# A change to a kernel

A Trainium2 kernel in raw Bass for eight cores. Each change is traced through the code before it is run; then its result is given, and at the end why.

## The inputs

From the reference program:

~~~python
D_MODEL = 1024
BATCH = 16
SEQ = 2048
DEPTH = 1
DEC_BATCH = 32
DEC_SEQ = 32
PAST_LEN = 2048
CHUNK = 64
D_MIX = 2 * D_MODEL
W_POOL = D_MIX // 2
W_MLSTM = D_MIX - W_POOL
POOL_WINDOWS = (2, 4, 8, 16)
N_POOL_GROUPS = 4
POOL_GW = W_POOL // N_POOL_GROUPS
POOL_BUF = 15
N_HEADS = 4
HEAD_DIM = W_MLSTM // N_HEADS
EPS = 1e-6
IN_SECTIONS = (W_POOL, W_POOL, W_MLSTM, W_MLSTM, W_MLSTM, W_MLSTM, W_MLSTM, N_HEADS, N_HEADS)
D_IN = 2 * W_POOL + 5 * W_MLSTM + 2 * N_HEADS
def setup_inputs(seed: int = 0) -> dict:
    key = jax.random.key(seed)
    ks = jax.random.split(key, 24)
    nrm = jax.random.normal
    f32 = jnp.float32
    return {
        'x_prompt': nrm(ks[0], (BATCH, SEQ, D_MODEL), f32),
        'x_sample': nrm(ks[1], (DEC_BATCH, DEC_SEQ, D_MODEL), f32),
        'c_prompt': nrm(ks[2], (BATCH, D_MODEL), f32),
        'c_sample': nrm(ks[3], (DEC_BATCH, D_MODEL), f32),
        'state_pool': nrm(ks[4], (DEPTH, DEC_BATCH, POOL_BUF, W_POOL), f32),
        'state_C': 0.1 * nrm(ks[5], (DEPTH, DEC_BATCH, N_HEADS, HEAD_DIM, HEAD_DIM), f32),
        'state_n': 0.1 * nrm(ks[6], (DEPTH, DEC_BATCH, N_HEADS, HEAD_DIM), f32),
        'state_m': nrm(ks[7], (DEPTH, DEC_BATCH, N_HEADS), f32),
        'w_ada': 0.5 * nrm(ks[8], (DEPTH, D_MODEL, 3 * D_MODEL), f32) * D_MODEL ** -0.5,
        'b_ada': 0.01 * nrm(ks[9], (DEPTH, 3 * D_MODEL), f32),
        'g_norm': 1.0 + 0.02 * nrm(ks[10], (DEPTH, D_MODEL), f32),
        'w_in': nrm(ks[11], (DEPTH, D_MODEL, D_IN), f32) * D_MODEL ** -0.5,
        'b_i': 0.1 * nrm(ks[12], (DEPTH, N_HEADS), f32),
        'b_f': jnp.linspace(3.0, 6.0, N_HEADS, dtype=f32)[None, :] + 0.1 * nrm(ks[13], (DEPTH, N_HEADS), f32),
        'w_pool': nrm(ks[14], (DEPTH, N_POOL_GROUPS, POOL_GW, POOL_GW), f32) * POOL_GW ** -0.5,
        'pool_scale': 1.0 + 0.02 * nrm(ks[15], (DEPTH, W_POOL), f32),
        'g_head': 1.0 + 0.02 * nrm(ks[16], (DEPTH, W_MLSTM), f32),
        'w_out': nrm(ks[17], (DEPTH, D_MIX, D_MODEL), f32) * D_MIX ** -0.5,
        'g_final': 1.0 + 0.02 * nrm(ks[18], (D_MODEL,), f32),
    }
~~~

## The kernel

This version passes the check below. Parts that the changes do not touch are left out, as marked.

~~~python
import contextlib
import numpy as np
import concourse.bass as bass
import concourse.mybir as mybir
from concourse.bass_utils import run_bass_kernel_spmd
F32 = mybir.dt.float32
BF16 = mybir.dt.bfloat16
AF = mybir.ActivationFunctionType
ALU = mybir.AluOpType
D = 1024
DIN = 7176
TP = 2048
# ... lines 13 to 15 left out
NT = 512
EPS = 1e-6
NCORES = 8
# ... lines 19 to 21 left out
    def did(self, sem, *event):
        self.count[sem] = self.count.get(sem, 0) + 1
        self.table[event] = (sem, self.count[sem])
        return self.sems(sem), 1
# ... lines 26 to 29 left out
    def over(self, *event):
        sem, value = self.known[event] if self.known else ("plan", 1)
        return self.sems(sem), value
# ... lines 33 to 37 left out
        before = self.uses[k - self.n] if k >= self.n else ()
# ... lines 39 to 41 left out
class Group:
    def __init__(self, col0, n, sample):
        self.col0, self.n, self.sample = col0, n, sample
        self.cols = slice(col0, col0 + n)
        self.npt = n // 128
        self.nseg, self.T = (4, 32) if sample else (1, n)
class Mb:
    def __init__(self, mi):
        self.mi = mi
        self.seq = mi // 2
        self.first = mi % 2 == 0
        self.last = mi % 2 == 1
        self.samples = mi == SAMPLE_BLOCK
        self.groups = [Group(0, NT, False), Group(NT, NT, False)]
        if self.samples:
            self.groups.append(Group(TMB, 4 * TS, True))
        self.ntg = len(self.groups)
        self.ntile = TMB // 128 + (1 if self.samples else 0)
    def row(self, i):
        return self.mi * TMB + i * 128 if i < TMB // 128 else 2 * TP
    def poolo(self, g):
        return ([("poolo", self.mi, g, "prompt")] if self.last else []) + ([("poolo", self.mi, g, "samples")] if self.samples else [])
SAMPLE_BLOCK = 2
SAMPLE_TILE = TMB // 128
MBS = [Mb(mi) for mi in range(4)]
def both(a, b, ra, rb):
    a, b = list(a), list(b)
    out = []
    while a or b:
        out += a[:ra] + b[:rb]
        a, b = a[ra:], b[rb:]
    return out
def spread(a, b):
    a, b = list(a), list(b)
    at = sorted([((k + 0.5) / len(a), 0, k) for k in range(len(a))] + [((k + 0.5) / len(b), 1, k) for k in range(len(b))])
    return [u for _, which, k in at for u in (b if which else a)[k]]
def work_order():
    out = [("pro",)]
    for tg in range(2):
        tiles = range(4 * tg, 4 * tg + 4)
        out += [("xsq", 0, i) for i in tiles] + [("xrs", 0, tg)] + [("xid", 0, i) for i in tiles]
    out += [("ada",), ("hT", 0, 0), ("hT", 0, 1)]
    hn, tr = [], []
    def flush(which):
        was, which[:] = list(which), []
        return was
    def part_in(m, i, tg):
# ... lines 89 to 98 stand in the diff
            pooling = [pooling[0] + pooling[1], [], pooling[2], pooling[3]]
        lead = [("kv", m.mi, i, tg, 0)]
        gr = m.groups[tg]
        if gr.sample:
# ... lines 103 to 115 stand in the diff
                yield [("upd",) + c]
            hn.append(("hn",) + c)
            tr.append(("tr",) + c)
    def part_norm(m, tiles):
        tiles = list(tiles)
        for k, i in enumerate(tiles):
            yield [("xsq", m.mi, i)] + ([("xid", m.mi, tiles[k - 1])] if k else [])
        yield [("xid", m.mi, tiles[-1])]
    for m in MBS:
        nxt = MBS[m.mi + 1] if m.mi + 1 < len(MBS) else None
        steps = [(i, tg) for i in range(4) for tg in range(m.ntg)]
        out.append(("gate", m.mi))
        for k, part in enumerate(part_in(m, *steps[0])):
            out += part
            if k == 0:
                out.append(("gateV", m.mi))
            if k == 2:
                out.append(("gateE", m.mi))
        out += [("gateT", m.mi)] + ([("pro2",), ("ldP", 0, 0), ("ldH", 0, 0), ("ldP", 0, 1), ("ldH", 0, 1)] if m.mi == 0 else []) + [("gbc", m.mi, "prompt")]
        for k, (i, tg) in enumerate(steps[:-1]):
            out += spread(part_dep(m, i, tg), part_in(m, *steps[k + 1]))
            if tg == m.ntg - 1:
                if i < 2:
                    out += [("ldP", m.mi, i + 2), ("ldH", m.mi, i + 2)]
# ... lines 140 to 157 stand in the diff
            norm = list(part_norm(nxt, range(4, 8)))
            if nxt.samples:
                norm += [[("xsq", nxt.mi, SAMPLE_TILE)], [("xid", nxt.mi, SAMPLE_TILE)]]
            out += spread(rest, norm)
            out += [("ldP", nxt.mi, 0), ("ldH", nxt.mi, 1), ("ldP", nxt.mi, 1), ("hT", nxt.mi, 1)] + ([("hT", nxt.mi, 2)] if nxt.samples else [])
        else:
            out += [u for part in rest for u in part]
    return out
UNITS = work_order()
CHUNKS = [u[1:] for u in UNITS if u[0] == "num"]
NUM = {c: k for k, c in enumerate(CHUNKS)}
HSTEPS = [(m.mi, i, tg) for m in MBS for i in range(4) for tg in range(m.ntg)]
def last_step(mi, back=0):
    return [st for st in HSTEPS if st[0] == mi][-1 - back]
def chunk_before(c, by):
    k = NUM[c] - by
    return CHUNKS[k] if k >= 0 else None
PAR = {step: k % 2 for k, step in enumerate(HSTEPS)}
def step_before(mi, i, tg):
    k = HSTEPS.index((mi, i, tg)) - 2
    return HSTEPS[k] if k >= 0 else None
def program(nc, st, known):
# ... lines 180 to 188 left out
    x_d = din("x", [NTOK, D])
    c_d = din("c", [6, D])
    sp_d = din("st_pool", [4, 15, D])
# ... lines 192 to 194 left out
    wada_d = din("w_ada", [D, 3 * D])
    vec_d = din("vecs", [6, D])
    win_d = din("w_in", [D, DIN])
# ... lines 198 to 200 left out
    wout_d = din("w_out", [2 * D, D])
    gfin_d = din("g_final", [1, D])
# ... lines 203 to 205 left out
    y_o = dout("y", [NTOK, D])
    pool_o = dout("pool_o", [6, 15, D])
# ... lines 208 to 212 left out
    scrG = nc.dram_tensor("scrG", [6, D], F32).ap()
# ... lines 214 to 223 left out
    gfin = sb("gfin", [128, D])
# ... lines 225 to 245 left out
    gm = two("gm", [128, 2, NT], BF16)
# ... lines 247 to 249 left out
    yv = two("yv", [128, D])
    yo = two("yo", [128, D])
# ... lines 252 to 257 left out
    hn = two("hn", [128, 256], BF16)
    stt = two("stt", [128, 16])
    xs = [xpT[p][:].rearrange("p a b -> p (a b)") for p in range(2)]
    ss = two("ss", [128, 4])
    xsn = two("xsn", [128, D])
    ssx = sb("ssx", [128, 3, 9])
    gate_bc = sb("gate_bc", [128, D])
# ... lines 265 to 267 left out
    stepb = [[b[:].rearrange("p a b -> p (a b)") for b in (qT[p], kT[p], gm[p], szp[p])] for p in range(2)]
# ... lines 269 to 272 left out
    def xbuf(mi, i):
        if mi == 0:
            return [xsn[0], xsn[1], yv[0], yv[1], yo[0], yo[1], gate_bc][i][:] if i < 7 else xs[0][:, 0:D]
# ... lines 276 to 280 left out
    did, dma, over = T.did, T.dma, T.over
    ring = Ring(4)
    block = st.enter_context(nc.Block())
    def gate_rows(m, part):
        if part == "samples":
            return [pstage[k // 2][0:4, k % 2 * 128:(k % 2 + 1) * 128] for k in range(4)]
        return yv[0][0:4, 0:TMB], yo[0][0:4, 0:TMB], gate_bc[0:4, 0:TMB], xsn[1][0:4, 0:TMB]
# ... lines 288 to 296 left out
    def dl_row(part):
        return sm4[0:4, 24:32] if part == "prompt" else sm4[0:4, 36:40]
    def last_even(mi):
        return (MBS[mi].ntile - 1) // 2 * 2
    def parts_of(m):
        return ["prompt", "samples"] if m.samples else ["prompt"]
    def chunk(c):
        mi, h, tg, j = c
# ... lines 305 to 308 left out
        mi, h, tg, j = c
# ... lines 310 to 319 left out
    def last_of_slot(mi, g):
        m = MBS[mi]
        after = m.poolo(g)
        return ("full",) + after[-1] if after else ("full", "zp", mi, g, m.ntg - 1, 1)
    def last_kv(mi, h):
        m = MBS[mi]
        return ("full", "kv", mi, h, m.ntg - 1, m.groups[-1].npt - 1)
    @block.tensor
    def _(pe):
# ... lines 329 to 364 left out
                b = take(("hT", mi, tg, q), ("hT", mi, tg, q))
                ps = banks[b][:].bitcast(BF16)
                for f in range(2):
                    for t in range(4):
                        ins = pe.transpose(out=ps[:, f * 512 + t * 128:f * 512 + (t + 1) * 128], in_=xh(tg * 4 + t)[:, (2 * q + f) * 128:(2 * q + f + 1) * 128], identity=identb[:])
                ins.then_inc(*did("pe_ring", "full", "hT", mi, tg, q))
        def pro2():
            mod(2)
            pe.wait_ge(*over("mod", 2))
            for half in range(2):
                b = take(("grow", half), ("grow", half))
                for fcl in range(4):
                    ins = pe.matmul(banks[b][0:6, fcl * 128:(fcl + 1) * 128], lhsT=modT[:, 16 + half * 4 + fcl, :], rhs=identf[:], start=True, stop=True)
                ins.then_inc(*did("pe_grow", "growT", half))
            pe.wait_ge(*over("stp"))
            b = take(("halos",), ("halos",))
            for fc in range(8):
                ins = pe.matmul(banks[b][:, fc * 60:(fc + 1) * 60], lhsT=xsn[0][0:60, fc * 128:(fc + 1) * 128], rhs=identf[0:60, 0:60], start=True, stop=True)
            ins.then_inc(*did("pe_ring", "full", "halos"))
        def fin(mi, i):
            for nh in (1, 0):
                b = take(("fin", mi, i, nh), ("yg", mi, i, nh))
                if nh == 1:
                    pe.wait_ge(*over("tr", mi, 3, i // 4, i % 4))
                if i == 0 and nh == 0:
                    for s in range(2):
                        for blk in range(2):
                            pe.wait_ge(*over("wA", mi, s, blk))
                if i == 0 and nh == 1:
                    pe.wait_ge(*over("wB", mi))
                for ec in range(16):
                    rhs = pslot[ec // 8][:, ec % 8, :] if nh == 0 else wo1[mi % 2][:, ec, :]
                    ins = pe.matmul(banks[b][:, 0:512], lhsT=ycatT[:, ec, i * 128:(i + 1) * 128], rhs=rhs, start=ec == 0, stop=ec == 15)
                ins.then_inc(*did("pe_ring", "full", "fin", mi, i, nh))
        def gate(m):
            mi = m.mi
            if mi == 0:
                pe.wait_ge(*over("wg"))
            for tg, gr in enumerate(m.groups):
                for q in (2, 3) if tg < 2 else (0,):
                    pe.wait_ge(*over("hT", mi, tg, q))
                for name, col in (("gi", 0), ("gf", 4)):
                    b = take((name, mi, tg), (name, mi, tg))
                    for kc in range(8):
                        ins = pe.matmul(banks[b][0:4, 0:gr.n], lhsT=wg[:, kc, col:col + 4], rhs=hT[:, kc, gr.cols], start=kc == 0, stop=kc == 7)
                    ins.then_inc(*did("pe_ring", "full", name, mi, tg))
        def gateT(m):
# ... lines 412 to 416 left out
            else:
                pe.wait_ge(*over("hn", *[c for c in CHUNKS if c[0] == mi - 1 and NUM[c] % 2 == 0][-1]))
            ndl = 12 if m.samples else 8
# ... lines 420 to 423 left out
            for ti in range(m.ntile):
                rb, rsp, rGn, rN = gate_rows(m, "samples" if ti == SAMPLE_TILE else "prompt")
# ... lines 426 to 434 left out
        def poolo(m, g, part):
            use = ("poolo", m.mi, g, part)
            cols = slice(TMB, TMB + 128) if part == "samples" else slice(TMB - 15, TMB)
# ... lines 438 to 441 left out
        def mix(m, g, tg, dcl):
            use = ("mix", m.mi, g, tg, dcl)
# ... lines 444 to 451 left out
        def kv(c):
            m, ti, cols, lc, cc = chunk(c)
            mi, h, tg, j = c
            b = take(("kv",) + c, ("PT",) + c, ("va",) + c)
# ... lines 456 to 467 left out
            ins.then_inc(*did("pe_ring", "full", "kv", *c))
        def num(c):
            m, ti, cols, lc, cc = chunk(c)
            par, p, sample = PAR[c[:3]], chunk_before(c, 1), ti == SAMPLE_TILE
            pe.wait_ge(*over("va", *c))
            if not sample:
# ... lines 474 to 481 left out
            if p2:
                pe.wait_ge(*over("hn", *p2))
# ... lines 484 to 486 left out
            if sample:
# ... lines 488 to 490 left out
                ins.then_inc(*did("pe_num", "num", *c))
# ... lines 492 to 494 left out
            ins.then_inc(*did("pe_num", "num", *c))
# ... lines 496 to 503 left out
        def tr(c):
            m, ti, cols, lc, cc = chunk(c)
            b = take(("tr",) + c, ("tr",) + c)
            ps = banks[b][:].bitcast(BF16)
            pe.wait_ge(*over("hn", *c))
            for dcl in range(2):
                ins = pe.transpose(out=ps[:, dcl * 128:(dcl + 1) * 128], in_=hn[cc][:, dcl * 128:(dcl + 1) * 128], identity=identb[:])
            ins.then_inc(*did("pe_ring", "full", "tr", *c))
        for what, *a in UNITS:
# ... lines 513 to 523 left out
            elif what == "fin":
                fin(*a)
# ... lines 526 to 529 left out
            elif what in ("xp", "zp"):
# ... lines 531 to 540 left out
            elif what == "mix":
                mix(m, *a[1:])
            elif what == "poolo":
                poolo(m, *a[1:])
            elif what == "kv":
                kv(tuple(a))
            elif what == "num":
                num(tuple(a))
            elif what == "upds":
                upds(*a)
            elif what == "tr":
                tr(tuple(a))
    @block.scalar
    def _(act):
        def xsq(mi, i):
            act.wait_ge(*over("x", mi, i))
            if mi and i == SAMPLE_TILE:
                act.wait_ge(*over("gm", *last_step(mi - 1)))
            elif mi:
                st = last_step(mi - 1, 1 - i // 4)
                end = MBS[mi - 1].groups[st[2]].npt - 1
                act.wait_ge(*[over("num", *st, end), over("num", *st, end), over("tr", *st, end), over("mix", *st, 1)][i % 4])
            act.activation(out=xh(i), in_=xbuf(mi, i), func=AF.Square, accum_out=ssx[:, 0, i:i + 1]).then_inc(*did("act_sq", "sq", mi, i))
# ... lines 564 to 567 left out
        def hTe(mi, tg):
            if mi == 0 and tg == 0:
                act.wait_ge(*over("A"))
            if mi and tg < 2:
                act.wait_ge(*over("full", "kv", mi - 1, 3, tg, 3))
# ... lines 573 to 579 left out
        def gate(m):
            mi = m.mi
            if mi:
                act.wait_ge(*over("yo", mi - 1, MBS[mi - 1].ntile - 1))
                act.wait_ge(*over("yst", mi - 1, last_even(mi - 1)))
            if mi == 0:
                act.wait_ge(*over("nbias"))
            if m.samples:
# ... lines 588 to 590 left out
            for tg, gr in enumerate(m.groups):
                rb, rsp, rGn, rN = gate_rows(m, "samples" if gr.sample else "prompt")
                cs = slice(0, 128) if gr.sample else gr.cols
                act.wait_ge(*over("full", "gi", mi, tg))
                act.activation(out=rb[:, cs], in_=banks[ring.bank[("gi", mi, tg)]][0:4, 0:gr.n], func=AF.Identity, bias=sm4[0:4, 0:1]).then_inc(*did("act_gate", "gi", mi, tg))
                act.wait_ge(*over("full", "gf", mi, tg))
                act.activation(out=rsp[:, cs], in_=banks[ring.bank[("gf", mi, tg)]][0:4, 0:gr.n], func=AF.Exp, scale=-1.0, bias=sm4[0:4, 2:3]).then_inc(*did("act_gate", "gf", mi, tg))
            act.wait_ge(*over("gf", mi, m.ntg - 1))
            for part in parts_of(m):
                rb, rsp, rGn, rN = gate_rows(m, part)
                act.activation(out=rsp, in_=rsp, func=AF.Ln, bias=1.0).then_inc(*did("act_gate", "ln", mi, part))
        def gateE(m):
            mi = m.mi
            for part in parts_of(m):
                rb, rsp, rGn, rN = gate_rows(m, part)
                act.wait_ge(*over("rwL", mi, part))
                act.activation(out=rsp, in_=rsp, func=AF.Exp)
                act.wait_ge(*over("rfl", mi, part))
                act.activation(out=rGn, in_=rGn, func=AF.Exp, scale=2.0).then_inc(*did("act_gate", "efl", mi, part))
                act.wait_ge(*over("dLr", mi, part))
                dLr = dl_row(part)
                act.activation(out=dLr, in_=dLr, func=AF.Exp).then_inc(*did("act_gate", "edL", mi, part))
        def zp(m, g, tg, f):
            mi = m.mi
            p, n = step_before(mi, g, tg), m.groups[tg].n
            if p and f == 0:
# ... lines 617 to 622 stand in the diff
            if what == "o" and f == 0 and HSTEPS.index((mi, h, tg)):
                act.wait_ge(*over("gm", *HSTEPS[HSTEPS.index((mi, h, tg)) - 1]))
            elif p and f == 0:
                end = MBS[p[0]].groups[p[2]].npt - 1
                if what == "k":
                    act.wait_ge(*over("num", *p, end))
                elif what == "z":
                    act.wait_ge(*over("tr", *p, end))
            act.wait_ge(*over("full", what, mi, h, tg, f))
            src = banks[ring.bank[(what, mi, h, tg, f)]][:, 0:n]
            if what == "k":
                act.activation(out=kT[par][:, f, 0:n], in_=src, func=AF.Identity, scale=0.0625).then_inc(*did("act_k", "k", mi, h, tg, f))
            elif what == "o":
                act.activation(out=so[:, f, 0:n], in_=src, func=AF.Sigmoid).then_inc(*did("act_o", "o", mi, h, tg, f))
            else:
                act.activation(out=gm[par][:, f, 0:n], in_=src, func=AF.Silu).then_inc(*did("act_z", "z", mi, h, tg, f))
        def poolo(m, g, part):
            use = ("poolo", m.mi, g, part)
            k, M = POOLO.index(use), 128 if part == "samples" else 15
            act.wait_ge(*over("full", *use))
            if part == "samples" and g == 0:
# ... lines 644 to 647 left out
        def kv(c):
# ... lines 649 to 655 left out
            act.activation(out=vaug[cc][:, 0:256], in_=banks[ring.bank[("kv",) + c]][:, 0:256], func=AF.Identity).then_inc(*did("act_va", "va", *c))
        def cb(c):
# ... lines 658 to 660 left out
            if p:
                act.wait_ge(*over("num", *p))
            if ti == SAMPLE_TILE:
                act.wait_ge(*over("full", "mix", c[0], c[1], 1, 1))
                act.wait_ge(*over("full", "mix", c[0], c[1], 2, 1))
                for j in range(4):
                    act.wait_ge(*over("ldC", c[1], j))
                    for dc in range(2):
                        ins = act.activation(out=Cbf_s(j, dc), in_=Cs[:, j, dc, :], func=AF.Identity, scale=dLbc[:, c[1], 8 + j:9 + j])
            else:
                act.wait_ge(*over(*state_ready(c)))
                ins = act.activation(out=Cbf[:], in_=Call[:, c[1]], func=AF.Identity, scale=dLbc[:, c[1], ti:ti + 1])
            ins.then_inc(*did("act_cb", "cb", *c))
        for what, *a in UNITS:
            m = MBS[a[0]] if a else None
            if what == "pro":
                act.wait_ge(*over("c"))
                act.activation(out=xs[0][0:6, 0:D], in_=xs[0][0:6, 0:D], func=AF.Silu).then_inc(*did("act_pro", "silu"))
            elif what == "xsq":
                xsq(*a)
            elif what == "xrs":
                of = slice(a[1] * 4, a[1] * 4 + 4)
                act.wait_ge(*over("var0", a[1]))
                act.activation(out=ssx[:, 1, of], in_=ssx[:, 1, of], func=AF.Sqrt).then_inc(*did("act_rs", "std0", a[1]))
            elif what == "xid":
# ... lines 686 to 691 stand in the diff
                gateE(m)
            elif what == "zp":
                zp(m, *a[1:])
            elif what in ("k", "o", "z"):
                koz(what, m, *a[1:])
            elif what == "poolo":
                poolo(m, *a[1:])
            elif what == "kv":
                kv(tuple(a))
            elif what == "cb":
                cb(tuple(a))
    @block.vector
    def _(dve):
        def pro():
            dve.wait_ge(*over("ident"))
            dve.tensor_copy(out=identb[:], in_=identf[:]).then_inc(*did("dve_pro", "identb"))
            dve.memset(sm4[0:4, 60:61], 1.0)
            dve.memset(maskS[:], 0.0).then_inc(*did("dve_pro", "maskS0"))
            dve.wait_ge(*over("mask"))
            dve.wait_ge(*over("maskS0"))
# ... lines 712 to 716 left out
            dve.tensor_scalar(out=sm4[0:4, 2:3], in0=sm4[0:4, 1:2], scalar1=-1.0, scalar2=None, op0=ALU.mult).then_inc(*did("dve_pro", "nbias"))
# ... lines 718 to 724 left out
        def mod(j):
            dve.wait_ge(*over("adaread", j))
            dve.tensor_tensor(out=modT[:, j * 8:(j + 1) * 8, :], in0=banks[ring.bank[("mod", j)]][:, 0:48].rearrange("p (a b) -> p a b", b=6),
                              in1=vecT[:, :, 3 + j:4 + j].to_broadcast([128, 8, 6]), op=ALU.add).then_inc(*did("dve_pro", "mod", j))
        def ada():
# ... lines 730 to 732 left out
            dve.tensor_scalar(out=Amod[:], in0=modT[:, 8:16, :], scalar1=1.0, scalar2=None, op0=ALU.add).then_inc(*did("dve_pro", "A1"))
            dve.wait_ge(*over("A1"))
            dve.tensor_tensor(out=Amod[:], in0=Amod[:], in1=vecT[:, :, 0:1].to_broadcast([128, 8, 6]), op=ALU.mult).then_inc(*did("dve_pro", "A"))
            dve.wait_ge(*over("A"))
        def hTe(mi, tg):
            if tg == 2:
# ... lines 739 to 741 left out
                dve.tensor_tensor(out=half, in0=ps, in1=Amod[:, :, 2:6].unsqueeze(3).to_broadcast([128, 8, 4, 32]), op=ALU.mult).then_inc(*did("dve_hT", "hTs"))
                dve.wait_ge(*over("hTs"))
                dve.tensor_tensor(out=hT[:, :, TMB:TMB + 128].rearrange("p f (j t) -> p f j t", j=4), in0=half,
                                  in1=modT[:, 0:8, 2:6].unsqueeze(3).to_broadcast([128, 8, 4, 32]), op=ALU.add).then_inc(*did("dve_hT", "hT", mi, tg, 0))
                return
            if mi:
                dve.wait_ge(*over("full", "kv", mi - 1, 3, tg, 3))
            for q in (1, 3):
                ps = banks[ring.bank[("hT", mi, tg, q)]][:].bitcast(BF16)
                dve.wait_ge(*over("full", "hT", mi, tg, q))
                for f in range(2):
                    fc, seq = 2 * q + f, MBS[mi].seq
                    ins = dve.tensor_scalar(out=hT[:, fc, tg * 512:(tg + 1) * 512], in0=ps[:, f * 512:(f + 1) * 512], scalar1=Amod[:, fc, seq:seq + 1], scalar2=modT[:, fc, seq:seq + 1],
                                            op0=ALU.mult, op1=ALU.add)
                ins.then_inc(*did("dve_hT", "hT", mi, tg, q))
        def xrs(tg):
            of = slice(tg * 4, tg * 4 + 4)
            dve.wait_ge(*over("sq", 0, tg * 4 + 3))
            dve.tensor_scalar(out=ssx[:, 1, of], in0=ssx[:, 0, of], scalar1=1.0 / D, scalar2=EPS, op0=ALU.mult, op1=ALU.add).then_inc(*did("dve_rs", "var0", tg))
            dve.wait_ge(*over("std0", tg))
            dve.reciprocal(out=ssx[:, 2, of], in_=ssx[:, 1, of]).then_inc(*did("dve_rs", "rstd0", tg))
        def pro2():
            mod(2)
            for half in range(2):
                dve.wait_ge(*over("growT", half))
                dve.tensor_copy(out=xsn[0][64:70, half * 512:(half + 1) * 512], in_=banks[ring.bank[("grow", half)]][0:6, 0:512]).then_inc(*did("dve_pro", "grow", half))
            dve.wait_ge(*over("full", "halos"))
# ... lines 769 to 776 stand in the diff
                    dve.wait_ge(*over("gate", mi, "prompt" if i == 0 else "samples"))
                dve.tensor_tensor(out=yv[s][:, nh * 512:(nh + 1) * 512], in0=banks[ring.bank[("fin", mi, i, nh)]][:, 0:512],
                                  in1=gate_bc[:, nh * 512:(nh + 1) * 512], op=ALU.mult).then_inc(*did("dve_yg", "yg", mi, i, nh))
# ... lines 780 to 794 stand in the diff
            dve.scalar_tensor_tensor(out=yo[s][:], in0=yv[s][:], scalar=ss[s][:, 2:3], in1=gfin[:], op0=ALU.mult, op1=ALU.mult).then_inc(*did("dve_yo", "yo", mi, i))
        def gate(m, part):
            mi, sample = m.mi, part == "samples"
            rb, rsp, rGn, rN = gate_rows(m, part)
            L, nch = (32, 4) if sample else (128, 8)
            n = L * nch
            def by_chunk(a):
                return a.rearrange("p (c l) -> p c l", l=L)
            dve.wait_ge(*over("ln", mi, part))
            for c0, t in [(j * 32, 32) for j in range(4)] if sample else [(0, TMB)]:
                ins = dve.tensor_tensor_scan(out=rGn[:, c0:c0 + t], data0=rsp[:, c0:c0 + t], data1=rsp[:, c0:c0 + t],
                                             initial=0.0 if sample or m.first else sm4[0:4, 3:4], op0=ALU.add, op1=ALU.max)
            ins.then_inc(*did("dve_gate", "Gn", mi, part))
            dve.wait_ge(*over("Gn", mi, part))
            dve.tensor_tensor(out=rb, in0=rb, in1=rGn, op=ALU.add).then_inc(*did("dve_gate", "rb", mi, part))
            dve.wait_ge(*over("rb", mi, part))
            if sample:
                dve.wait_ge(*over("m0"))
                for j in range(4):
                    of = slice(j * 32, (j + 1) * 32)
                    ins = dve.tensor_tensor_scan(out=rN[:, of], data0=rb[:, of], data1=rb[:, of], initial=sm4[0:4, 8 + j:9 + j], op0=ALU.max, op1=ALU.max)
# ... lines 816 to 820 left out
            if sample:
                dve.tensor_tensor(out=sm4[0:4, 40:44], in0=Rv, in1=Gv, op=ALU.subtract).then_inc(*did("dve_mends", "mend", mi, part))
            elif m.last:
                dve.tensor_tensor(out=sm4[0:4, 44 + m.seq:45 + m.seq], in0=rN[:, n - 1:n], in1=rGn[:, n - 1:n], op=ALU.subtract).then_inc(*did("dve_mend", "mend", mi, part))
            dLr = dl_row(part)
            Rp = sm4[0:4, 8:12] if sample else sm4[0:4, 16:24]
            if not sample:
# ... lines 828 to 833 left out
                if not m.last:
# ... lines 835 to 838 left out
            dve.wait_ge(*(over("mend", mi, part) if sample or m.last else over("carry", mi)))
            dve.tensor_tensor(out=by_chunk(rGn), in0=by_chunk(rGn), in1=Rbc, op=ALU.subtract).then_inc(*did("dve_gate", "rfl", mi, part))
            dve.tensor_tensor(out=dLr, in0=Rp, in1=Rv, op=ALU.subtract).then_inc(*did("dve_gate", "dLr", mi, part))
        def gateE(m):
            mi = m.mi
            for part in parts_of(m):
                at, nch = (8, 4) if part == "samples" else (0, 8)
                dve.wait_ge(*over("edL", mi, part))
                dve.tensor_tensor(out=Xd[0:4, :, at:at + nch], in0=dl_row(part).unsqueeze(1).to_broadcast([4, 4, nch]),
                                  in1=identf[0:4, 0:4].unsqueeze(2).to_broadcast([4, 4, nch]), op=ALU.mult).then_inc(*did("dve_gate", "Xd", mi, part))
        def gateT(m):
# ... lines 850 to 853 left out
            nw, ndl = m.ntile * 4, 12 if m.samples else 8
            dve.tensor_copy(out=dLbc[:, :, 0:ndl], in_=banks[4][:, 128:176].rearrange("p (a b) -> p a b", b=12)[:, :, 0:ndl])
            dve.tensor_copy(out=wLT[:, 0:nw], in_=banks[4][:, 0:nw])
            dve.tensor_scalar(out=fl2T[:, 0:nw], in0=banks[4][:, 64:64 + nw], scalar1=EPS, scalar2=None, op0=ALU.mult).then_inc(*did("dve_gate", "gc", mi))
        def halo_in(m, g, tg):
# ... lines 859 to 868 left out
            for f in range(2):
                E = ext(gr, par, f)
                if gr.sample:
# ... lines 872 to 883 left out
        def win(m, g, tg, f):
# ... lines 885 to 887 left out
            bufs = win_bufs(gr, g, yv if f == 0 else yo)
# ... lines 889 to 892 left out
            else:
                if mi == 0 and g == 0 and tg == 0:
                    dve.wait_ge(*over("xid", 0, 7))
                if mi and g == 0 and tg == 0:
                    pm = MBS[mi - 1]
                    dve.wait_ge(*over("yst", mi - 1, pm.ntile - 1))
                    dve.wait_ge(*over("yst", mi - 1, pm.ntile - 2))
                dve.wait_ge(*over("xp", mi, g, tg, 1))
                for k in range(steps):
# ... lines 902 to 904 left out
                    dve.tensor_tensor(out=bufs[k % 2][:, :, lo:total], in0=cur[:, :, lo:total], in1=cur[:, :, lo - step:total - step], op=ALU.add).then_inc(*did("dve_wadd", "wadd", mi, g, tg, k))
# ... lines 906 to 909 left out
            if p:
                dve.wait_ge(*over("full", "mix", *p, 1))
            if tg == 0 and SAMPLE_BLOCK in (mi, mi - 1):
                before = (mi, g - 1) if g else (mi - 1, 3)
                if before[0] == SAMPLE_BLOCK:
                    dve.wait_ge(*over("num", *before, 2, 0))
            edge = m.first and tg == 0
            ins = dve.scalar_tensor_tensor(out=seg(gr, pooledT[par][:, f, 0:gr.n]), in0=cur[:, :, 15:total], scalar=1.0 / w, in1=E[:, :, 15:total], op0=ALU.mult, op1=ALU.subtract)
            if edge:
# ... lines 919 to 921 left out
                dve.tensor_tensor(out=oth[:, 0, 0:w - 1], in0=cur[:, 0, 15:15 + w - 1], in1=invc[:, 0:w - 1], op=ALU.mult).then_inc(*did("dve_edge", "edge", mi, g, f))
# ... lines 923 to 925 left out
            if not m.last and tg == 1:
                dve.tensor_copy(out=halo[:, 2 * g + f, :], in_=E[:, 0, gr.T:gr.T + 15]).then_inc(*did("dve_hsave", "halosave", mi, g, f))
        def mix(m, g, tg, dcl):
            mi, use, gr = m.mi, ("mix", m.mi, g, tg, dcl), m.groups[tg]
            if mi and g == 0 and tg == 0 and dcl == 0:
                dve.wait_ge(*over("full", "fin", mi - 1, MBS[mi - 1].ntile - 1, 0))
            dve.wait_ge(*over("full", *use))
            dve.wait_ge(*over("zp", mi, g, tg, dcl))
            dve.scalar_tensor_tensor(out=ycatT[:, 2 * g + dcl, gr.cols], in0=banks[ring.bank[use]][:, 0:gr.n], scalar=vecT[:, 2 * g + dcl, 1:2],
                                     in1=szp[PAR[use[1:4]]][:, dcl, 0:gr.n], op0=ALU.mult, op1=ALU.mult).then_inc(*did("dve_mix", *use))
# ... lines 936 to 940 left out
        def q(m, h, tg, f):
            use, n = ("q", m.mi, h, tg, f), m.groups[tg].n
            p = step_before(m.mi, h, tg)
            if p and f == 0:
                dve.wait_ge(*over("num", *p, MBS[p[0]].groups[p[2]].npt - 1))
            dve.wait_ge(*over("full", *use))
            dve.tensor_copy(out=qT[PAR[(m.mi, h, tg)]][:, f, 0:n], in_=banks[ring.bank[use]][:, 0:n]).then_inc(*did("dve_q", *use))
        def kv(c):
# ... lines 949 to 952 left out
            dve.wait_ge(*over("full", "kv", *c))
            if NUM[c] == 0 or CHUNKS[NUM[c] - 1][0] != c[0]:
                dve.wait_ge(*over("gc", c[0]))
            dve.tensor_scalar(out=kw[cc][:], in0=banks[ring.bank[("kv",) + c]][:].bitcast(BF16)[:, 512:768],
                              scalar1=wLT[:, at:at + 1], scalar2=None, op0=ALU.mult).then_inc(*did("dve_kw", "kw", *c))
        def S(c):
            m, ti, cols, lc, cc = chunk(c)
            p2, at = chunk_before(c, 2), ti * 4 + c[1]
            if p2:
                dve.wait_ge(*over("num", *p2))
# ... lines 963 to 966 left out
            dve.scalar_tensor_tensor(out=PT[cc][:], in0=banks[ring.bank[("kv",) + c]][:, 384:512], scalar=wLT[:, at:at + 1], in1=(maskS if ti == SAMPLE_TILE else maskT)[:],
                                     op0=ALU.mult, op1=ALU.mult).then_inc(*did("dve_PT", "PT", *c))
        def hnorm(c):
# ... lines 970 to 972 left out
            if p2:
                dve.wait_ge(*over("full", "tr", *p2))
            dve.wait_ge(*over("pow", *c))
            dve.tensor_scalar(out=hn[cc][:], in0=banks[4 + cc][:, 0:256], scalar1=t[:, 6:7], scalar2=t[:, 12:13], op0=ALU.subtract, op1=ALU.mult).then_inc(*did("dve_hn", "hn", *c))
        def tr(c):
            m, ti, cols, lc, cc = chunk(c)
            mi, h, tg, j = c
            dve.wait_ge(*over("full", "tr", *c))
            if j == 0:
                dve.wait_ge(*over("gm", mi, h, tg))
            ps = banks[ring.bank[("tr",) + c]][:].bitcast(BF16)
            for dcl in range(2):
                ins = dve.scalar_tensor_tensor(out=ycatT[:, 8 + 2 * h + dcl, cols], in0=ps[:, dcl * 128:(dcl + 1) * 128], scalar=vecT[:, 2 * h + dcl, 2:3],
                                               in1=gm[PAR[c[:3]]][:, dcl, lc], op0=ALU.mult, op1=ALU.mult)
            ins.then_inc(*did("dve_tr", "tr", *c))
        def upds(mi, h, j):
# ... lines 989 to 991 left out
            ins = dve.scalar_tensor_tensor(out=Cs[:, j], in0=Cs[:, j], scalar=dLbc[:, h, 8 + j:9 + j], in1=kvb[:, :, 0:257], op0=ALU.mult, op1=ALU.add)
            ins.then_inc(*(did("dve_C", "Csj", mi, h, j) if j < 3 else did("dve_C", "C", *c)))
        def upd(c):
            m, ti, cols, lc, cc = chunk(c)
            h, t, at = c[1], stt[cc], ti * 4 + c[1]
            if ti < SAMPLE_TILE:
# ... lines 998 to 1000 left out
                dve.scalar_tensor_tensor(out=Call[:, h], in0=Call[:, h], scalar=dLbc[:, h, ti:ti + 1], in1=kvb[:, :, 0:257], op0=ALU.mult, op1=ALU.add).then_inc(*did("dve_C", "C", *c))
            dve.wait_ge(*over("num", *c))
# ... lines 1003 to 1005 left out
            dve.tensor_scalar(out=t[:, 8:9], in0=banks[4 + cc][:, 256:257], scalar1=EPS ** 0.5, scalar2=None, op0=ALU.mult).then_inc(*did("dve_st", "st1", *c))
            dve.wait_ge(*over("st1", *c))
            dve.scalar_tensor_tensor(out=t[:, 9:10], in0=t[:, 8:9], scalar=t[:, 8:9], in1=fl2T[:, at:at + 1], op0=ALU.mult, op1=ALU.max).then_inc(*did("dve_st", "st2", *c))
            dve.wait_ge(*over("st2", *c))
            dve.tensor_tensor(out=t[:, 11:12], in0=t[:, 9:10], in1=t[:, 7:8], op=ALU.add).then_inc(*did("dve_st", "st4", *c))
        for what, *a in UNITS:
# ... lines 1012 to 1022 left out
            elif what == "fin":
                fin(m, a[1])
            elif what == "tail":
                tail(m, a[1])
# ... lines 1027 to 1039 left out
            elif what == "mix":
                mix(m, *a[1:])
# ... lines 1042 to 1045 left out
            elif what == "kv":
                kv(tuple(a))
                S(tuple(a))
            elif what == "hn":
                hnorm(tuple(a))
            elif what == "tr":
                tr(tuple(a))
            elif what == "upds":
                upds(*a)
            elif what == "upd":
                upd(tuple(a))
    @block.gpsimd
    def _(pool):
# ... lines 1059 to 1092 left out
        def ldWA(s):
# ... lines 1094 to 1098 left out
        def win(m, g, tg):
# ... lines 1100 to 1102 left out
            bufs = win_bufs(gr, g, yv)
            if g == 0 and tg == 0:
                pool.wait_ge(*(over("yo", mi - 1, MBS[mi - 1].ntile - 1) if mi else over("xid", 0, 7)))
# ... lines 1106 to 1110 left out
            for k in range(g + 1):
                step, lo = 2 ** k, 2 ** (k + 1) - 1
                ins = pool.tensor_tensor(out=bufs[k % 2][:, :, lo:total], in0=cur[:, :, lo:total], in1=cur[:, :, lo - step:total - step], op=ALU.add)
# ... lines 1114 to 1118 left out
        for what, *a in UNITS:
# ... lines 1120 to 1125 left out
            elif what == "ldH":
                if a != [0, 0]:
                    ldH(*a)
            elif what == "ldWA" and a[0] == 0:
                ldWA(a[1])
            elif what == "ldWB" and a[0] == 0:
                pool.wait_ge(*over(*last_kv(0, 2)))
                pool.wait_ge(*over("scH", 2))
                pool.dma_start(out=wo1[0], in_=wout_d[:, 512:1024].rearrange("(kc p) n -> p kc n", p=128)).then_inc(*dma("ld_WB", "wB", 0))
            elif what == "xsq" and a[0]:
                mi, i = a
                pool.wait_ge(*over("sq", mi, i))
                pool.tensor_scalar(out=ssx[:, 1, i:i + 1], in0=ssx[:, 0, i:i + 1], scalar1=1.0 / D, scalar2=EPS, op0=ALU.mult, op1=ALU.add).then_inc(*did("pool_n", "varn", mi, i))
                pool.wait_ge(*over("varn", mi, i))
                pool.tensor_tensor(out=ssx[:, 2, i:i + 1], in0=ssx[:, 1, i:i + 1], in1=mhalf[:, 0:1], op=ALU.pow).then_inc(*did("pool_rn", "rstdn", mi, i))
            elif what in ("fin", "tail"):
                mi, i = a
                if what == "fin":
                    i -= 1
                if i >= 0:
# ... lines 1146 to 1151 stand in the diff
                win(m, a[1], a[2])
            elif what == "gm":
                mi, h, tg = a
                pool.wait_ge(*over("o", mi, h, tg, 1))
                pool.wait_ge(*over("z", mi, h, tg, 1))
                par, n = PAR[(mi, h, tg)], m.groups[tg].n
                pool.tensor_tensor(out=gm[par][:, :, 0:n], in0=gm[par][:, :, 0:n], in1=so[:, :, 0:n], op=ALU.mult).then_inc(*did("pool_gm", "gm", mi, h, tg))
            elif what == "upd":
                c = tuple(a)
                t = stt[NUM[c] % 2]
                pool.wait_ge(*over("st4", *c))
                pool.tensor_tensor(out=t[:, 12:13], in0=t[:, 11:12], in1=mhalf[:, 0:1], op=ALU.pow).then_inc(*did("pool_pow", "pow", *c))
    @block.sync
    def _(sp):
        stores = {}
        def store(out, in_, sem_name, *event, **kw):
            stores[sem_name] = event
            sp.dma_start(out=out, in_=in_, **kw).then_inc(*dma(sem_name, *event))
        def pro():
            sp.dma_start(out=xs[0][0:6, 0:D], in_=c_d).then_inc(*dma("xs0", "c"))
            sp.dma_start(out=identf[:], in_=ident_d).then_inc(*dma("ld_ident", "ident"))
            sp.dma_start(out=xs[1][0:6, 0:D], in_=vec_d).then_inc(*dma("xs1", "vec"))
# ... lines 1174 to 1179 left out
            sp.dma_start(out=gfin[:], in_=gfin_d.to_broadcast([128, D])).then_inc(*dma("ld_gfin", "gfin"))
# ... lines 1181 to 1188 left out
        def gbc(m, part):
            if m.mi == 0:
                sp.wait_ge(*over("scG"))
            elif part == "prompt":
                sp.wait_ge(*over("yg", m.mi - 1, MBS[m.mi - 1].ntile - 1, 0))
            sp.wait_ge(*(over("gT", m.mi) if part == "prompt" else over("yg", m.mi, SAMPLE_TILE - 1, 0)))
            if part == "prompt":
                sp.dma_start(out=gate_bc[:], in_=scrG[m.seq:m.seq + 1, :].to_broadcast([128, D])).then_inc(*dma("gate", "gate", m.mi, part))
                return
            for j in range(4):
                sp.dma_start(out=gate_bc[j * 32:(j + 1) * 32, :], in_=scrG[2 + j:3 + j, :].to_broadcast([32, D])).then_inc(*dma("gate", "gate", m.mi, part))
        def xld(mi, i):
            if mi:
                if i >= 2:
                    sp.wait_ge(*over("xid", mi, i - 2))
                else:
# ... lines 1205 to 1209 left out
                    elif MBS[mi - 1].samples:
# ... lines 1211 to 1214 left out
        def fin(m, i):
            mi = m.mi
            if 0 < i and i + 1 < m.ntile:
                xres(mi, i + 1)
            if i:
                tail(m, i - 1)
        def xres(mi, k):
            m = MBS[mi]
            if k >= 2:
                sp.wait_ge(*over("res", mi, k - 2))
            else:
# ... lines 1226 to 1229 left out
                if not m.last:
                    sp.wait_ge(*over("halosave", mi, 3, 1))
            sp.dma_start(out=xs[k % 2][:, 0:D], in_=x_d[m.row(k):m.row(k) + 128, :]).then_inc(*dma("xs%d" % (k % 2), "xs", mi, k))
        def tail(m, i):
            sp.wait_ge(*over("yo", m.mi, i))
            store(y_o[m.row(i):m.row(i) + 128, :], yo[i % 2][:], "o_y%d" % (i % 2), "yst", m.mi, i)
        def ldP(mi, g):
# ... lines 1237 to 1244 left out
            else:
                sp.wait_ge(*over("full", "fin", mi - 1, MBS[mi - 1].ntile - 1, 0))
# ... lines 1247 to 1253 left out
        def ldH(mi, h):
# ... lines 1255 to 1266 left out
            else:
                sp.wait_ge(*over("full", "fin", mi - 1, MBS[mi - 1].ntile - 1, 0))
# ... lines 1269 to 1275 left out
        def ldWA(mi, s):
# ... lines 1277 to 1311 left out
        def upd(c):
            m, ti, cols, lc, cc = chunk(c)
            mi, h = c[:2]
            if m.last and ti == 7:
                sp.wait_ge(*over("C", *c))
                store_C(m.seq, h, Call[:, h], "o_C%d" % h, ("Cst", mi, h))
        for what, *a in UNITS:
# ... lines 1319 to 1329 left out
            elif what == "xres":
                xres(*a)
            elif what == "fin":
                fin(m, a[1])
            elif what == "tail":
                tail(m, a[1])
# ... lines 1336 to 1339 left out
            elif what == "ldWA":
                ldWA(*a)
# ... lines 1342 to 1347 left out
            elif what == "gate":
                if m.last:
                    sp.wait_ge(*over("mend", m.mi, "prompt"))
                    store(m_o[m.seq:m.seq + 1, :].rearrange("o h -> h o"), sm4[0:4, 44 + m.seq:45 + m.seq], "o_m%d" % m.seq, "mst", m.mi, allow_slow_non_contiguous=True)
                if m.samples:
                    sp.wait_ge(*over("mend", m.mi, "samples"))
                    store(m_o[2:6, :].rearrange("o h -> h o"), sm4[0:4, 40:44], "o_ms", "mst_s", m.mi, allow_slow_non_contiguous=True)
            elif what == "poolo":
                mi, g, part = a
                k = POOLO.index(("poolo", mi, g, part))
                sp.wait_ge(*over("po", mi, g, part))
                if part == "prompt":
# ... lines 1360 to 1365 left out
            elif what == "upd":
                upd(tuple(a))
# ... lines 1368 to 1372 left out
POOLO = [u for u in UNITS if u[0] == "poolo"]
# ... lines 1374 to 1388 left out
def make_in_maps(x_prompt, x_sample, c_prompt, c_sample, state_pool, state_C, state_n, state_m,
# ... lines 1390 to 1392 left out
    vecs = f(np.stack([np.asarray(g_norm)[0], np.asarray(pool_scale)[0], np.asarray(g_head)[0],
                       np.asarray(b_ada)[0, 0:D], np.asarray(b_ada)[0, D:2 * D], np.asarray(b_ada)[0, 2 * D:3 * D]], axis=0))
    shared = {
        "w_ada": f(np.asarray(w_ada)[0]), "vecs": vecs, "w_in": f(np.asarray(w_in)[0]),
        "b_i": f(np.asarray(b_i)[0].reshape(4, 1)), "b_f": f(np.asarray(b_f)[0].reshape(4, 1)),
        "w_pool": f(np.asarray(w_pool)[0]), "w_out": f(np.asarray(w_out)[0]), "g_final": f(np.asarray(g_final).reshape(1, D)),
# ... lines 1399 to 1402 left out
    for c in range(NCORES):
        m = dict(shared)
        m["x"] = f(np.concatenate([xp[2 * c].reshape(TP, D), xp[2 * c + 1].reshape(TP, D), xsm[4 * c:4 * c + 4].reshape(4 * TS, D)], axis=0))
# ... lines 1406 to 1412 left out
def kernel(**inputs):
# ... lines 1414 to 1417 left out
    res = run_bass_kernel_spmd(nc, in_maps, core_ids=list(range(NCORES)))
    R_ = res.results
    y_prompt = np.zeros((16, TP, D), np.float32)
    y_sample = np.zeros((32, TS, D), np.float32)
    pp = np.zeros((1, 16, 15, D), np.float32); pc = np.zeros((1, 16, 4, 256, 256), np.float32)
    pn = np.zeros((1, 16, 4, 256), np.float32); pm = np.zeros((1, 16, 4), np.float32)
    sp_ = np.zeros((1, 32, 15, D), np.float32); sc = np.zeros((1, 32, 4, 256, 256), np.float32)
    sn = np.zeros((1, 32, 4, 256), np.float32); sm = np.zeros((1, 32, 4), np.float32)
    for c in range(NCORES):
# ... lines 1427 to 1430 left out
        y_sample[4 * c:4 * c + 4] = y[2 * TP:].reshape(4, TS, D)
# ... lines 1432 to 1436 left out
~~~

## The check

Each version is built for the chip and then run in the instruction-level simulator with its race detector on. The run must end, and the outputs must be finite and agree with the reference within bounds. A version can fail by a data race, a semaphore race, a deadlock, NaN or inf, wrong values, a read of memory that it has not written, or a refusal by the build. The simulator fills memory that was never written with NaN and refuses most reads of bytes that still belong to an earlier tile.

## Change 1, to the kernel above

~~~diff
--- before.py
+++ after.py
@@ -89,10 +89,11 @@
         yield [("halo", m.mi, i, tg), ("xp", m.mi, i, tg, 0)]
         yield [("xp", m.mi, i, tg, 1)]
         yield [("zp", m.mi, i, tg, 0), ("wsum", m.mi, i, tg)]
-        yield [("zp", m.mi, i, tg, 1)]
+        yield [("zp", m.mi, i, tg, 1)] + ([("poolo", m.mi, i, "prompt")] if m.last and (i, tg) == (3, 1) else [])
         yield ([("C0", m.mi, i)] if tg == 0 else [("Cs", m.mi, i)] if m.groups[tg].sample else []) + [("q", m.mi, i, tg, 0)]
+        early = (i, tg) == (3, 1) and not m.samples
         for k, name in enumerate(["q", "k", "k", "o", "o", "z", "z"]):
-            yield [(name, m.mi, i, tg, (k + 1) % 2)] + ([("gm", m.mi, i, tg)] if k == 6 else [])
+            yield ([("ldWA", m.mi, 1)] if early and k == 0 else []) + [(name, m.mi, i, tg, (k + 1) % 2)] + ([("gm", m.mi, i, tg)] if k == 6 else [])
     def part_dep(m, i, tg):
         pooling = [[("win", m.mi, i, tg, 0)], [("win", m.mi, i, tg, 1)], [("mix", m.mi, i, tg, 0)], [("mix", m.mi, i, tg, 1)]]
         if (i, tg) == (3, m.ntg - 1):
@@ -103,13 +104,13 @@
             yield [("poolo", m.mi, i, "samples")] + pooling[0]
             for part in pooling[1:]:
                 yield part
-        if m.last and tg == 1:
+        if m.last and tg == 1 and i < 3:
             lead = [("poolo", m.mi, i, "prompt")] + lead
         for j in range(gr.npt):
             c = (m.mi, i, tg, j)
             yield lead + flush(hn) + [("cb",) + c] + (pooling[j] if gr.npt == 4 else [])
             lead = []
-            yield ([("kv", m.mi, i, tg, j + 1)] if j + 1 < gr.npt else []) + [("num",) + c] + flush(tr) + ([] if gr.sample else [("upd",) + c])
+            yield ([("kv", m.mi, i, tg, j + 1)] if j + 1 < gr.npt else []) + [("num",) + c] + (flush(tr) if (i, tg, j) != (3, 1, 3) or gr.sample else []) + ([] if gr.sample else [("upd",) + c])
             if gr.sample:
                 for sj in range(4):
                     yield [("upds", m.mi, i, sj)]
@@ -140,18 +141,18 @@
                 else:
                     out += [("xin", m.mi + 1)] if nxt else []
                     out += [("ldWA", m.mi, 0), ("ldWB", m.mi)]
-        out += [("xres", m.mi, 0), ("ldWA", m.mi, 1), ("xres", m.mi, 1)]
+        out += [("xres", m.mi, 0)] + ([("ldWA", m.mi, 1)] if m.samples else []) + [("xres", m.mi, 1)]
         dep = list(part_dep(m, *steps[-1]))
-        lead, dep = dep[:2], dep[2:]
+        lead, dep = dep[:2], dep[2:] + [flush(hn)]
         out += [u for part in lead for u in part]
         if nxt:
             out += spread(dep, both(part_norm(nxt, range(4)), [[("fin", m.mi, i)] for i in range(4)], 1, 1))
         else:
             out += spread(dep, [[("fin", m.mi, i)] for i in range(4)])
-        out += flush(hn) + flush(tr)
         rest = [[("fin", m.mi, i)] for i in range(4, 8)]
         if m.samples:
             rest += [[("gbc", m.mi, "samples"), ("fin", m.mi, SAMPLE_TILE)]]
+        rest[0] += flush(tr)
         rest[-1] += [("tail", m.mi, m.ntile - 1)]
         if nxt:
             out += [("ldH", nxt.mi, 0), ("hT", nxt.mi, 0)]
@@ -617,6 +618,12 @@
                 act.wait_ge(*over("mix", *p, 1))
             act.wait_ge(*over("full", "zp", mi, g, tg, f))
             act.activation(out=szp[PAR[(mi, g, tg)]][:, f, 0:n], in_=banks[ring.bank[("zp", mi, g, tg, f)]][:, 0:n], func=AF.Silu).then_inc(*did("act_zp", "zp", mi, g, tg, f))
+        def square(m, i):
+            s = i % 2
+            act.wait_ge(*over("res", m.mi, i))
+            if i >= 2:
+                act.wait_ge(*over("yst", m.mi, i - 2))
+            act.activation(out=yo[s][:], in_=yv[s][:], func=AF.Square, accum_out=ss[s][:, 0:1]).then_inc(*did("act_ss", "ss", m.mi, i))
         def koz(what, m, h, tg, f):
             mi = m.mi
             p, par, n = step_before(mi, h, tg), PAR[(mi, h, tg)], m.groups[tg].n
@@ -686,6 +693,10 @@
                 xid(*a)
             elif what == "hT":
                 hTe(*a)
+            elif what == "fin" and a[1]:
+                square(m, a[1] - 1)
+            elif what == "tail":
+                square(m, a[1])
             elif what == "gate":
                 gate(m)
             elif what == "gateE":
@@ -769,8 +780,8 @@
             dve.tensor_copy(out=halos[:], in_=banks[ring.bank[("halos",)]][:, 0:480].rearrange("p (a b c) -> p a b c", a=8, b=4)).then_inc(*did("dve_pro", "halos"))
         def fin(m, i):
             mi, s = m.mi, i % 2
-            if i:
-                tail(m, i - 1)
+            if i >= 2:
+                dve.wait_ge(*over("yo", mi, i - 2))
             for nh in (1, 0):
                 dve.wait_ge(*over("full", "fin", mi, i, nh))
                 if nh == 1 and i in (0, SAMPLE_TILE):
@@ -780,15 +791,10 @@
             dve.wait_ge(*over("yg", mi, i, 0))
             dve.wait_ge(*over("xs", mi, i))
             dve.tensor_tensor(out=yv[s][:], in0=yv[s][:], in1=xs[s][:, 0:D], op=ALU.add).then_inc(*did("dve_res", "res", mi, i))
-            dve.wait_ge(*over("res", mi, i))
-            if i >= 2:
-                dve.wait_ge(*over("yst", mi, i - 2))
-            dve.scalar_tensor_tensor(out=yo[s][:], in0=yv[s][:], scalar=1.0, in1=yv[s][:], op0=ALU.mult, op1=ALU.mult,
-                                     accum_out=ss[s][:, 0:1]).then_inc(*did("dve_ss", "ss", mi, i))
+            if i:
+                tail(m, i - 1)
         def tail(m, i):
             mi, s = m.mi, i % 2
-            dve.wait_ge(*over("ss", mi, i))
-            dve.tensor_scalar(out=ss[s][:, 1:2], in0=ss[s][:, 0:1], scalar1=1.0 / D, scalar2=EPS, op0=ALU.mult, op1=ALU.add).then_inc(*did("dve_ss", "var", mi, i))
             dve.wait_ge(*over("rstd", mi, i))
             if mi == 0 and i == 0:
                 dve.wait_ge(*over("gfin"))
@@ -1146,6 +1152,8 @@
                     t = ss[i % 2]
                     if mi == 0 and i == 0:
                         pool.wait_ge(*over("mhalf"))
+                    pool.wait_ge(*over("ss", mi, i))
+                    pool.tensor_scalar(out=t[:, 1:2], in0=t[:, 0:1], scalar1=1.0 / D, scalar2=EPS, op0=ALU.mult, op1=ALU.add).then_inc(*did("pool_v", "var", mi, i))
                     pool.wait_ge(*over("var", mi, i))
                     pool.tensor_tensor(out=t[:, 2:3], in0=t[:, 1:2], in1=mhalf[:, 0:1], op=ALU.pow).then_inc(*did("pool_r", "rstd", mi, i))
             elif what == "wsum":
~~~

### Trace

**Step 1. Hunks, in order.**
1. `part_in`: `poolo(mi,3,"prompt")` joins the `zp(3,1,1)` part in last blocks. `ldWA(mi,1)` goes before `q` f=1 of step (3,1) in blocks without samples. Touches `pslot[1]`, ring takes and the `poolo` staging.
2. `part_dep`: the prompt `poolo` lead now only for i<3; chunk (3,1,3) no longer flushes `tr`.
3. Block tail: `ldWA(mi,1)` stays there only for the sample block; `flush(hn)` becomes the last `dep` part; `flush(tr)` follows `fin` 4.
4. ACT `square`: reads `yv[s]`, writes `yo[s]` and `ss[s][:,0:1]`, semaphore `act_ss`.
5. ACT dispatch: `fin` with i>0 runs square(i-1); `tail` runs square(i).
6. DVE `fin`: `tail(i-1)` moves to the end; a new wait `yo(i-2)` starts it.
7. DVE: square and variance removed, with the waits on `res`, `yst` and `ss`.
8. Pool: variance on `ss[s]`, semaphore `pool_v`.

**Step 2. Does `ldWA(mi,1)` overwrite weights still in use?** `pslot[1]` holds group 3. By `last_of_slot`, its last reader is `poolo(mi,3,prompt)` where `m.last`, otherwise `zp(mi,3,ntg-1,1)`.
- Blocks 1 and 3: unit order is zp f=1, `poolo`, q f=0, `ldWA`, q f=1. The last reader precedes the load.
- Block 0: ntg=2, so `zp(0,3,1,1)` also precedes it.
- Block 2: `early` is false because of `not m.samples`, so the load stays behind `zp(3,2,1)`.

The waits inside `ldWA` (1094 to 1098, 1277 to 1311) are left out. What shows is that each event they could need from PE now lies at an earlier unit. `ldWA 0` and `ldWB` are appended after the (2,ntg-1) iteration, so they still precede `ldWA 1`. `fin` waits on `wA` for both s and both blk at i=0, nh=0. No failure appears in the printed lines.

**Step 3. Is the early `poolo` supplied with its data?** Its columns are `slice(TMB - 15, TMB)` of hT, group 1, which xp and zp of (3,1) already read. hT's next overwrite waits on `full kv(mi,3,1,3)`, after `poolo` in PE order. The order within `POOLO` stays g=0,1,2,3, since g=2's `poolo` is in `part_dep(2,1)`, earlier. PE, ACT and SP all take their place from `UNITS`, so ring numbering and staging parity agree.

**Step 4. Does delaying `tr` starve a double buffer?** Block 0, step (3,1):
- j=0 flushes tr(3,0,3); j=1 flushes tr(3,1,0); j=2 flushes tr(3,1,1).
- j=3 starts with hn(3,1,2), whose `hnorm` waits on tr(3,1,0): issued.
- The final part is hn(3,1,3), waiting on tr(3,1,1): issued at j=2.
- tr(3,1,2) and tr(3,1,3) come after `fin` 4.

`hn[cc]` thus holds chunks 2 and 3 in different slots, both live, and nothing else writes them until the next block's chunks, whose `hnorm` waits on `full tr` two chunks back.

Block 2: (3,1,3) is not a sample chunk, so tr(3,1,2) is held there as well. Step (3,2) flushes hn(3,1,3), waiting on tr(3,1,1), then flushes both tr after its `num`. hn(3,2,0) comes last and waits on tr(3,1,2), already issued. `num(3,2,0)` waits on hn(3,1,2), issued. No cycle.

**Step 5. Does a `fin` consume ycatT before `tr` writes it?** `fin` nh=1 waits on `("tr", mi, 3, i // 4, i % 4)`. `fin` 4 needs tr(3,1,0), `fin` 5 tr(3,1,1), `fin` 6 tr(3,1,2), `fin` 7 tr(3,1,3). Outside block 2 the last two are appended to `rest[0]`, ahead of `fin` 5. In block 2 they are flushed in step (3,2), and `fin` 8 needs tr(3,2,0), which is in `rest[0]`. Each wait looks back.

**Step 6. Do the next block's norms meet the late `tr`?** `xsq` with i%4==2 waits on `tr(*st, end)` before `xh` is written.
- Block 0 to 1, i=2: st is (3,0), tr(3,0,3) lies in `lead`.
- i=6: tr(3,1,3), at 0.125 in the spread. Next block without samples: `xsq` 6 at 2.5/5 = 0.5. Into block 2, norm has 7 parts: 2.5/7 = 0.36. After both.
- Block 2 to 3, i=2: st is (3,1). `dep` after the lead has mix, mix, a, b, four `upds`, `upd`, hn: 10 parts; b, with tr(3,1,3), is at 0.35. `xsq` 2 is part 4 of 9, at 0.5. After it. i=6 needs tr(3,2,0): 0.1 against 0.5.

So ACT does not wait on a later unit.

**Step 7. Is `square` ordered on `yv`, `yo` and `ss`?**
- `yv[s]`: `act.wait_ge(*over("res", m.mi, i))` orders the read. The next writer, yg(i+2), waits on `yo(i)`, which follows `rstd(i)`, `var(i)`, `ss(i)`.
- `yo[s]`, i≥2: `yst(i-2)` closes the old store. DVE's yo(i) write comes after `rstd(i)`, hence after the ACT write and after that store; the removed `yst` wait is carried by this chain.
- `yo[s]`, i=0,1: earlier users include the window buffers for f=1, on DVE, and the previous block's stores. DVE `win` waits on both last `yst`. Both wins of (3,ntg-1) sit in `lead`, and res(0) follows them in DVE's queue; the Trainium skill's PSUM page calls VectorE's queue strict FIFO. In block 2 mix f=1 at 0.15 precedes `fin` 0 at 0.167 too.
- `ss[s]`: column 0 of i is written after `yst(i-2)`, which follows Pool's read. Columns 1 and 2 inherit that chain through `ss(i)`.

Could the next block's gate touch `yo[0]` early? ACT gate waits on `yo` of the last tile and `yst` of `last_even`; both imply the last squares.

**Step 8. Does the rotation deadlock?** Unit `fin` 1: DVE does yg(1), res(1), then waits rstd(0); Pool waits ss(0); ACT waits res(0), from unit `fin` 0. SP issues xres(2) after res(0), then waits yo(0).
Unit `fin` 5: DVE first waits yo(3), issued in `fin` 4; res(5) needs xs(5), loaded by SP in `fin` 4 after res(3); ACT square(4) waits res(4) and yst(2), stored by SP in `fin` 3.
Last, `fin` 7: DVE's tail(6) needs square(6), with yst(4) from `fin` 5. Unit `tail`: square(7) needs res(7) and yst(5), issued in `fin` 6. Block 2's `fin` 8 needs xs(8), issued by SP at `fin` 7 since 8 < 9; `gbc` waits yg(7), a unit earlier. No cycle.

**Step 9. Legality and counts.** `square` is an SBUF activation with a [128,1] accumulator, as `xsq` uses; Pool's operands are SBUF fp32. `act_ss` and `pool_v` each have one issuing engine. `var` leaves `dve_res`; the counts follow `did`. No old name is left unwritten: `ss` and `var` have new writers.

**Step 10. Weighing.** No fault remains. The riskiest new access is ACT's write to `yo[s]`, closed by `yst(i-2)` for i≥2 and by `res` after DVE's `win` waits for i<2. Next is the early load of `pslot[1]`, whose own wait is left out but whose last readers now all come earlier. The forecast is a pass.

Verdict before the run: it passes the check (chance of passing: 85 in 100).

### Result

The version failed with a data race.

~~~text
RaceCondition: Single-core race (core 0)
READ(sb_ycatT) without proper synchronization with prior op WRITE(sb_ycatT) which is DVE instruction #2197, but this READ is only synchronized with DVE instructions through #2193.
Prior Instruction I-17766 : DVE TensorScalarPtr out=[dt.bfloat16@sb_ycatT_set+8576:[[18432, 128], [1, 512]]] in=[dt.float32@ps2_set:[[512, 128], [1, 512]], dt.float32@sb_vecT_set+43:[[48, 128], [1, 1]], dt.bfloat16@sb_szp1_set+512:[[1024, 128], [1, 512]]] op0=AluOpType.mult reverse0=False op1=AluOpType.mult reverse1=False apply_transpose=False is_tensor_scalar_addr=False is_scalar_tensor_tensor=True is_tensor_tensor_scan=False negate_second_output=False  update:S[s_dve_mix]++1
Current Instruction I-10547 :  PE Matmult out=[dt.float32@ps1_set:[[512, 128], [1, 512]]] in=[dt.bfloat16@sb_hslot1_set+3584:[[10240, 128], [1, 512]], dt.bfloat16@sb_ycatT_set+8576:[[18432, 128], [1, 128]]] start_tensor_calc=False stop_tensor_calc=False tile_size=(128, 128) tile_position=(0, 0) 
~~~

## Trying a fix

The message's READ is the PE matmul. 8576 is 7 * 1152 + 512, and weight offset 3584 is 7 * 512, so it is ec=7 of `fin` 4 with nh=1. DVE #2197 is mix (3,1,1), which writes those columns; PE is ordered only through #2193. Of the writers of `ycatT`, `fin` waits only for `tr`, and tr(3,1,0) precedes this mix in DVE's order. The mix was covered through `Ring(4)`: the old order was mix, tr 2, `fin` 3 twice, tr 3, whose take waited for the mix. The changed `flush(tr)` lines remove both takes. In block 3, with no hT between, `fin` 4 nh=1 is the third take after the mix and reuses the bank of `fin` 2 nh=0. Step 5 checked only `tr`. The reader must wait for its mix; doing so in `fin` covers every block and keeps the late `tr`.

~~~diff
--- before.py
+++ after.py
@@ -388,4 +388,5 @@
                 if nh == 1:
                     pe.wait_ge(*over("tr", mi, 3, i // 4, i % 4))
+                    pe.wait_ge(*over("mix", mi, 3, i // 4, 1))
                 if i == 0 and nh == 0:
                     for s in range(2):
~~~

The mix (3, i // 4, 1) is the last pooled write to the tile's columns, and all mixes come from DVE in order, so its count covers both dcl and every earlier group. It lies in an earlier unit than the `fin` that waits, including (3,1,1) before `fin` 3 and (3,2,1) before `fin` 8, so no cycle arises. No semaphore total changes. The failure was late in the last block, which leaves little room for another fault. Chance of passing: 91 in 100.

The patched version passed the check.

The pass confirms the missing wait on the mix and that it closes no cycle; the patched version was not run on a chip. It cures the fault and keeps the late `tr`; for later tiles of a group the wait repeats what PE already has. One slip in the try: before the change tr 2 followed both takes of `fin` 3, the last dep part lying at 0.917, past `fin` 3. tr 3 was still the fourth take after the mix.

## Why change 1 failed

Engines run independently, and only semaphores order them, as the Trainium skill's overview page states. Before the change two things in tr(3,1,3), ahead of `fin` 4, covered these lines: its bank take, and its `over("hn", *c)`, since DVE runs that `hnorm` after the mix. Neither names `ycatT`. A chip has the same unordered read; whether it gives wrong values there was not tested.

The trace in hindsight. Step 5 failed. It asked "Does a `fin` consume ycatT before `tr` writes it?" and closed with "Each wait looks back", treating `tr` as the only writer, although `for ec in range(16)` also reads the rows that DVE `mix` writes.

Step 4 located the moved `tr` units but asked only whether a buffer starved, not what their takes and `over("hn", *c)` had been ordering for PE. Step 10's "No fault remains" inherits this.

Step 9 names the wrong semaphore: the removed `var` counted on `dve_ss`, as the removed `ss` did, not on `dve_res`. The slip has no part in the failure.

Step 2 misnames the last reader for block 2. `Mb.poolo` also lists a `"samples"` use there, so `last_of_slot` gives `poolo(2,3,"samples")`. That unit comes after `ldWA(2,1)`, so Step 2's claim that each event the loads could need from PE lies at an earlier unit does not hold there. The change leaves this load where it was, so this too has no part in the failure.

To carry over. When work units are moved past a consumer on one engine, list every writer of each buffer the consumer reads and check that a remaining wait covers each. The moved unit's own waits may have ordered a writer it never names.
